# Attention query/key operands merged into one tile per head group, the score matmuls regrouped, and the buffer homes of the FFN left sums adapted

A Trainium2 kernel in Tile, reviewed for correctness before it was run.

## The reference

~~~python
import jax, jax.numpy as jnp
from jax import lax
import numpy as np
D_MODEL = 1024
BATCH = 1
SEQ = 256
DEPTH = 2
N_HEADS = 16
HEAD_DIM = 64
ATTN_DIM = N_HEADS * HEAD_DIM
ROT_DIM = HEAD_DIM // 4
ROPE_THETA = 500000.0
D_FF = 2816
FFN_RESIDUAL_WEIGHT = 0.5
N_A_LAYERS = DEPTH // 2
N_B_LAYERS = DEPTH - N_A_LAYERS
DILATION_PAIRS = ((128, 1), (512, 4), (2048, 16))
MOBA_BLOCK = 256
MOBA_TOPK = 3
MOBA_Q_CHUNK = 32
RMS_EPS = 1e-6
kernel_name = 'hybrid_dilated_moba_yoco'
def rmsnorm(x, g):
    xf = x.astype(jnp.float32)
    y = xf * lax.rsqrt(jnp.mean(xf * xf, axis=-1, keepdims=True) + RMS_EPS)
    return (y * g.astype(jnp.float32)).astype(x.dtype)
def swiglu(h, w_gate, w_up, w_down):
    return (jax.nn.silu(h @ w_gate) * (h @ w_up)) @ w_down
def partial_rotary(t, pos):
    half = ROT_DIM // 2
    inv_freq = ROPE_THETA ** (-jnp.arange(half, dtype=jnp.float32) / half)
    ang = pos.astype(jnp.float32)[:, None] * inv_freq[None, :]
    cos, sin = jnp.cos(ang), jnp.sin(ang)
    tf = t.astype(jnp.float32)
    x1, x2 = tf[..., :half], tf[..., half:ROT_DIM]
    out = jnp.concatenate([x1 * cos - x2 * sin, x1 * sin + x2 * cos, tf[..., ROT_DIM:]], axis=-1)
    return out.astype(t.dtype)
def dilated_branch(q, k, v, window, dil):
    B, H, S, Dh = q.shape
    blk = window // dil
    span = blk * dil
    s_pad = -(-S // span) * span
    L = s_pad // dil
    nb = L // blk
    def to_sub(t):
        t = jnp.pad(t, ((0, 0), (0, 0), (0, s_pad - S), (0, 0)))
        t = t.reshape(B, H, L, dil, Dh).transpose(0, 1, 3, 2, 4)
        return t.reshape(B, H, dil, nb, blk, Dh)
    qs, ks, vs = to_sub(q), to_sub(k), to_sub(v)
    def with_prev(t):
        prev = jnp.pad(t, ((0, 0), (0, 0), (0, 0), (1, 0), (0, 0), (0, 0)))[:, :, :, :-1]
        return jnp.concatenate([prev, t], axis=4)
    kk, vv = with_prev(ks), with_prev(vs)
    s = jnp.einsum('bhrnqd,bhrnkd->bhrnqk', qs, kk).astype(jnp.float32) * (HEAD_DIM ** -0.5)
    qi = jnp.arange(blk)[:, None]
    kj = jnp.arange(2 * blk)[None, :]
    diff = blk + qi - kj
    band = (diff >= 0) & (diff <= blk)
    has_prev = (jnp.arange(nb)[:, None, None] > 0) | (kj[None] >= blk)
    mask = band[None] & has_prev
    s = jnp.where(mask, s, -jnp.inf)
    m = jnp.max(s, axis=-1, keepdims=True)
    p = jnp.exp(s - m)
    l = jnp.sum(p, axis=-1, keepdims=True)
    o = jnp.einsum('bhrnqk,bhrnkd->bhrnqd', (p / l).astype(v.dtype), vv)
    lse = m + jnp.log(l)
    def from_sub(t):
        X = t.shape[-1]
        t = t.reshape(B, H, dil, L, X).transpose(0, 1, 3, 2, 4).reshape(B, H, s_pad, X)
        return t[:, :, :S]
    return from_sub(o), from_sub(lse)[..., 0]
def mixer_a(h, w_qkv, w_o, pos):
    B, S, _ = h.shape
    qkv = (h @ w_qkv).reshape(B, S, 3, N_HEADS, HEAD_DIM).transpose(2, 0, 3, 1, 4)
    q, k, v = partial_rotary(qkv[0], pos), partial_rotary(qkv[1], pos), qkv[2]
    outs, lses = [], []
    for window, dil in DILATION_PAIRS:
        o_i, lse_i = dilated_branch(q, k, v, window, dil)
        outs.append(o_i)
        lses.append(lse_i)
    wts = jax.nn.softmax(jnp.stack(lses, axis=0), axis=0)
    o = jnp.sum(wts[..., None] * jnp.stack(outs, axis=0).astype(jnp.float32), axis=0).astype(h.dtype)
    return o.transpose(0, 2, 1, 3).reshape(B, S, ATTN_DIM) @ w_o
def shared_kv(h_stream, kv_norm, kv_w, pos):
    B, S, _ = h_stream.shape
    hn = rmsnorm(h_stream, kv_norm)
    kv = (hn @ kv_w).reshape(B, S, 2, N_HEADS, HEAD_DIM).transpose(2, 0, 3, 1, 4)
    k, v = partial_rotary(kv[0], pos), kv[1]
    s_pad = -(-S // MOBA_BLOCK) * MOBA_BLOCK
    pad = ((0, 0), (0, 0), (0, s_pad - S), (0, 0))
    k_pad, v_pad = jnp.pad(k, pad), jnp.pad(v, pad)
    nb = s_pad // MOBA_BLOCK
    k_mean = jnp.mean(k_pad.reshape(B, N_HEADS, nb, MOBA_BLOCK, HEAD_DIM).astype(jnp.float32), axis=3)
    return k_pad, v_pad, k_mean.astype(k.dtype)
def mixer_b(h, w_q, w_o, k_pad, v_pad, k_mean, pos):
    B, S, _ = h.shape
    q = (h @ w_q).reshape(B, S, N_HEADS, HEAD_DIM).transpose(0, 2, 1, 3)
    q = partial_rotary(q, pos)
    nb = k_mean.shape[2]
    ksel = min(MOBA_TOPK, nb)
    k_blocks = k_pad.reshape(B, N_HEADS, nb, MOBA_BLOCK, HEAD_DIM)
    v_blocks = v_pad.reshape(B, N_HEADS, nb, MOBA_BLOCK, HEAD_DIM)
    n_chunks = S // MOBA_Q_CHUNK
    q_chunks = q.reshape(B, N_HEADS, n_chunks, MOBA_Q_CHUNK, HEAD_DIM).transpose(2, 0, 1, 3, 4)
    gather = jax.vmap(jax.vmap(lambda blocks, idx: blocks[idx]))
    scale = HEAD_DIM ** -0.5
    def chunk_attend(args):
        c, qc = args
        t = c * MOBA_Q_CHUNK + jnp.arange(MOBA_Q_CHUNK)
        own = (c * MOBA_Q_CHUNK) // MOBA_BLOCK
        gate = jnp.einsum('bhqd,bhnd->bhqn', qc, k_mean).astype(jnp.float32)
        gate = jnp.where(jnp.arange(nb) < own, gate, -jnp.inf)
        _, sel = lax.top_k(gate, ksel)
        valid = sel < own
        k_s = gather(k_blocks, sel)
        v_s = gather(v_blocks, sel)
        s_sel = jnp.einsum('bhqd,bhqnkd->bhqnk', qc, k_s).astype(jnp.float32) * scale
        s_sel = jnp.where(valid[..., None], s_sel, -jnp.inf).reshape(B, N_HEADS, MOBA_Q_CHUNK, ksel * MOBA_BLOCK)
        k_o = lax.dynamic_slice_in_dim(k_pad, own * MOBA_BLOCK, MOBA_BLOCK, axis=2)
        v_o = lax.dynamic_slice_in_dim(v_pad, own * MOBA_BLOCK, MOBA_BLOCK, axis=2)
        s_own = jnp.einsum('bhqd,bhkd->bhqk', qc, k_o).astype(jnp.float32) * scale
        causal = (own * MOBA_BLOCK + jnp.arange(MOBA_BLOCK))[None, :] <= t[:, None]
        s_own = jnp.where(causal, s_own, -jnp.inf)
        p = jax.nn.softmax(jnp.concatenate([s_sel, s_own], axis=-1), axis=-1).astype(qc.dtype)
        p_sel = p[..., :ksel * MOBA_BLOCK].reshape(B, N_HEADS, MOBA_Q_CHUNK, ksel, MOBA_BLOCK)
        p_own = p[..., ksel * MOBA_BLOCK:]
        return (jnp.einsum('bhqnk,bhqnkd->bhqd', p_sel, v_s)
                + jnp.einsum('bhqk,bhkd->bhqd', p_own, v_o))
    out = lax.map(chunk_attend, (jnp.arange(n_chunks), q_chunks))
    out = out.transpose(1, 0, 3, 2, 4).reshape(B, S, ATTN_DIM)
    return out @ w_o
def setup_inputs(seed: int = 0) -> dict:
    key = jax.random.key(seed)
    ks = jax.random.split(key, 18)
    f32 = jnp.float32
    def w(k, shape, fan_in):
        return jax.random.normal(k, shape, f32) * (fan_in ** -0.5)
    def gain(k, shape):
        return 1.0 + 0.02 * jax.random.normal(k, shape, f32)
    return {
        'x': jax.random.normal(ks[0], (BATCH, SEQ, D_MODEL), f32),
        'ffn1_norm': gain(ks[1], (DEPTH, D_MODEL)),
        'ffn1_w_gate': w(ks[2], (DEPTH, D_MODEL, D_FF), D_MODEL),
        'ffn1_w_up': w(ks[3], (DEPTH, D_MODEL, D_FF), D_MODEL),
        'ffn1_w_down': w(ks[4], (DEPTH, D_FF, D_MODEL), D_FF),
        'mix_norm': gain(ks[5], (DEPTH, D_MODEL)),
        'ffn2_norm': gain(ks[6], (DEPTH, D_MODEL)),
        'ffn2_w_gate': w(ks[7], (DEPTH, D_MODEL, D_FF), D_MODEL),
        'ffn2_w_up': w(ks[8], (DEPTH, D_MODEL, D_FF), D_MODEL),
        'ffn2_w_down': w(ks[9], (DEPTH, D_FF, D_MODEL), D_FF),
        'a_w_qkv': w(ks[10], (N_A_LAYERS, D_MODEL, 3 * ATTN_DIM), D_MODEL),
        'a_w_o': w(ks[11], (N_A_LAYERS, ATTN_DIM, D_MODEL), ATTN_DIM),
        'kv_norm': gain(ks[12], (D_MODEL,)),
        'kv_w': w(ks[13], (D_MODEL, 2 * ATTN_DIM), D_MODEL),
        'b_w_q': w(ks[14], (N_B_LAYERS, D_MODEL, ATTN_DIM), D_MODEL),
        'b_w_o': w(ks[15], (N_B_LAYERS, ATTN_DIM, D_MODEL), ATTN_DIM),
        'final_norm': gain(ks[16], (D_MODEL,)),
    }
def reference(x, ffn1_norm, ffn1_w_gate, ffn1_w_up, ffn1_w_down, mix_norm,
              ffn2_norm, ffn2_w_gate, ffn2_w_up, ffn2_w_down, a_w_qkv, a_w_o,
              kv_norm, kv_w, b_w_q, b_w_o, final_norm):
    pos = jnp.arange(x.shape[1], dtype=jnp.int32)
    h = x
    shared = None
    for layer in range(DEPTH):
        h = h + FFN_RESIDUAL_WEIGHT * swiglu(rmsnorm(h, ffn1_norm[layer]),
                                             ffn1_w_gate[layer], ffn1_w_up[layer], ffn1_w_down[layer])
        hn = rmsnorm(h, mix_norm[layer])
        if layer < N_A_LAYERS:
            h = h + mixer_a(hn, a_w_qkv[layer], a_w_o[layer], pos)
        else:
            j = layer - N_A_LAYERS
            h = h + mixer_b(hn, b_w_q[j], b_w_o[j], shared[0], shared[1], shared[2], pos)
        h = h + FFN_RESIDUAL_WEIGHT * swiglu(rmsnorm(h, ffn2_norm[layer]),
                                             ffn2_w_gate[layer], ffn2_w_up[layer], ffn2_w_down[layer])
        if layer == N_A_LAYERS - 1:
            shared = shared_kv(h, kv_norm, kv_w, pos)
    return rmsnorm(h, final_norm)
_drawn_inputs = setup_inputs
def setup_inputs(seed=0):
    import zlib
    import numpy as np
    out = dict(_drawn_inputs(seed))
    spreads = {}
    factors = {'ffn1_norm': 4.464,
     'mix_norm': 6.527,
     'ffn2_norm': 5.076,
     'kv_norm': 8.0,
     'final_norm': 2.859}
    for name, (base, spread) in spreads.items():
        noise = np.random.default_rng([zlib.crc32(name.encode()), seed]).standard_normal(out[name].shape)
        drawn = base * np.exp(spread * noise) if base else spread * noise
        out[name] = __import__('jax').numpy.asarray(drawn.astype(out[name].dtype))
    for name, factor in factors.items():
        out[name] = (out[name] * factor).astype(out[name].dtype)
    return out
~~~

## The kernel before

This version passed the check below.

Parts that the change does not touch are left out, as marked.

~~~python
from contextlib import ExitStack
import numpy as np
import concourse.bass as bass
import concourse.tile as tile
from concourse import mybir
from concourse.masks import make_identity
from concourse._compat import with_exitstack
F32 = mybir.dt.float32
F32R = mybir.dt.float32r
AF = mybir.ActivationFunctionType
ALU = mybir.AluOpType
P = 128
S = 256
NT = S // P
D = 1024
KD = D // P
F = 2816
KF = F // P
H = 16
DH = 64
HG = 4
NG = H // HG
ROT = 16
HALF = ROT // 2
Q = 32
LEAD = 4
EPS = 1e-6
SCALE = DH ** -0.5
BIG = 1e30
GAINS = [("ffn1_norm", 0), ("mix_norm", 0), ("ffn2_norm", 0), ("kv_norm", None),
         ("ffn1_norm", 1), ("mix_norm", 1), ("ffn2_norm", 1)]
LAST_O = ("o", H // 2 - 1)
GX = len(GAINS) * KD
HOMES = ("mk", "gf", "qkh", "qkh", "pT", "kx6", "kx4", "kx2", "kx0")
def shape_constants():
    inv = np.float32(500000.0) ** (-np.arange(HALF, dtype=np.float32) / np.float32(HALF))
    ang = np.arange(S, dtype=np.float32)[:, None] * inv.astype(np.float32)[None, :]
    cos, sin = np.cos(ang).astype(np.float32), np.sin(ang).astype(np.float32)
    rot = np.zeros((NT, P, 2, ROT), np.float32)
    for t in range(NT):
        c, s = cos[t * P:(t + 1) * P], sin[t * P:(t + 1) * P]
        rot[t, :, 0] = np.concatenate([c, c], axis=1)
        rot[t, :, 1] = np.concatenate([-s, s], axis=1)
    diff = np.arange(S)[:, None] - np.arange(S)[None, :]
    causal = diff >= 0
    count = np.zeros((S, S), np.float32)
    for window, dil in ((128, 1), (512, 4), (2048, 16)):
        count += causal & (diff <= window) & (diff % dil == 0)
    masks = np.zeros((2, P, 3 * P), np.float32)
    for i, c in enumerate((count, causal.astype(np.float32))):
        with np.errstate(divide="ignore"):
            m = np.where(c > 0, np.log(np.maximum(c, 1)) / SCALE, -BIG).astype(np.float32)
        masks[i, :, :P] = m[:P, :P]
        masks[i, :, P:] = m[P:]
    return rot, masks
@with_exitstack
def trunk(ctx: ExitStack, tc: tile.TileContext, a: dict, out: bass.AP):
    nc = tc.nc
    PS = bass.MemoryType.PSUM
    const = ctx.enter_context(tc.tile_pool(name="const", bufs=1))
    rawp = ctx.enter_context(tc.tile_pool(name="rawp", bufs=4))
    wp = ctx.enter_context(tc.tile_pool(name="wp", bufs=8))
    xp = ctx.enter_context(tc.tile_pool(name="xp", bufs=1))
    ap_ = ctx.enter_context(tc.tile_pool(name="ap", bufs=22))
    ep = ctx.enter_context(tc.tile_pool(name="ep", bufs=5))
    pp = ctx.enter_context(tc.tile_pool(name="pp", bufs=2))
    sp = ctx.enter_context(tc.tile_pool(name="sp", bufs=4))
    accp = ctx.enter_context(tc.tile_pool(name="accp", bufs=5, space=PS))
    trp = ctx.enter_context(tc.tile_pool(name="trp", bufs=3, space=PS))
    aside = ctx.enter_context(tc.tile_pool(name="aside", bufs=1, space=bass.MemoryType.DRAM))
    def atile(shape, dt=F32, name="a"):
        return ap_.tile(shape, dt, tag="a", name=name)
    def acc(name):
        return accp.tile([P, 512], F32, tag="acc", name=name)
    def flat(ap):
        return ap.rearrange("p c n -> p (c n)")
    def parts_of(hi, lo, src, scale=1.0, later=None):
        def rest():
            if isinstance(scale, float):
                return first, nc.vector.tensor_sub(lo, src, hi.bitcast(F32))
            return first, nc.vector.scalar_tensor_tensor(lo, src, scale, hi.bitcast(F32), op0=ALU.mult, op1=ALU.subtract)
        first = nc.scalar.activation(hi, src, AF.Copy, scale=scale)
        (later or (lambda call: call()))(rest)
    def etile(name, dt=F32):
        return ep.tile([P, S], dt, tag="e", name=name)
    def trt(name):
        return trp.tile([P, 512], F32, tag="tr", name=name)
    both = const.tile([P, GX + KD * S], F32, name="gains_hT")
    gT, hT = both[:, :GX], both[:, GX:].rearrange("p (k s) -> p k s", s=S)
    def load_x(engine, k, end):
        cols = slice(GX + k * S if k else 0, GX + end * S)
        engine.dma_start(both[:, cols], a["gains_xT"][:, cols])
    early = rawp.tile([P, 2, 2, 512], F32, tag="raw", name="raw_0")
# ... lines 94 to 101 left out
    mean = const.tile([P, 1], F32, name="mean")
    nc.vector.memset(mean, 1.0 / D)
    expo = const.tile([P, 1], F32, name="expo")
    nc.vector.memset(expo, -0.5)
    def table(func, after):
        scrap = sp.tile([P, 1], F32, tag="scrap", name="scrap")
        nc.scalar.activation(scrap, after, func, scale=0.0)
    table(AF.Silu, expo)
    ident = const.tile([P, P], F32, name="ident")
    make_identity(nc, ident)
    blocks_mean = const.tile([P, P], F32, name="blocks_mean")
    same = const.tile([P, Q], F32, name="same")
# ... lines 114 to 119 left out
    rot = const.tile([P, NT, 2, ROT], F32, name="rot")
    def load_mask(i):
        mask = xp.tile([P, 3 * P], F32, tag="mk", name=f"mask_{i}")
# ... lines 123 to 130 left out
    def unit(name, k, n, srcs, behind=()):
        raw = rawp.tile([P, k, n], F32, tag="raw", name=f"raw_{name}")
# ... lines 133 to 136 left out
        for j in range(0, k, 1024 // n):
            kk = min(1024 // n, k - j)
            wh = wp.tile([P, kk, n], F32R, tag="wh", name=f"wh_{name}_{j}")
            wl = wp.tile([P, kk, n], F32R, tag="wl", name=f"wl_{name}_{j}")
# ... lines 141 to 167 left out
    def gain(k, gi, name, tag="x"):
        if tag == "x":
            if k % 2 == 0:
                twos[name] = xp.tile([P, 2, 2, S], F32R, tag=f"xx{k // 2}", name=f"x_{name}_{k}")
            x = twos[name][:, k % 2]
        else:
            x = xp.tile([P, 2, S], F32R, tag=f"{tag}{k}", name=f"x_{name}_{k}")
# ... lines 175 to 179 left out
    class Norm:
        def __init__(self, gi, name):
            self.gi, self.name, self.x, self.late, self.col, self.row = gi, name, [], [], None, None
        def block(self, k):
            self.scale(k)
            self.square(k)
        def scale(self, k):
            self.x.append(gain(k, self.gi, self.name))
        def square(self, k):
            if k % 2:
                self.two_squares(k - 1)
        def two_squares(self, k):
# ... lines 192 to 197 left out
            if k == KD - 2:
                self.ss = sp.tile([P, S], F32, tag="ss", name=f"ss_{self.name}", bufs=1)
                nc.vector.tensor_add(self.ss, self.two[:, 0], self.two[:, 1])
        def finish(self):
# ... lines 202 to 204 left out
            v = sp.tile([P, NT], F32, tag="var", name=f"v_{self.name}")
            marks[self.name] = [nc.vector.tensor_scalar_add(v, ps[:, :NT], EPS)]
            r = sp.tile([P, NT], F32, tag="rms", name=f"c_{self.name}")
            nc.gpsimd.tensor_tensor(r, v, expo.to_broadcast([P, NT]), op=ALU.pow)
            self.col = [r[:, t:t + 1] for t in range(NT)]
        def fold(self):
            turned = etile(f"t_{self.name}")
            nc.vector.transpose(turned, self.ss)
            self.part = sp.tile([P, S // Q], F32, tag="part", name=f"part_{self.name}")
            nc.vector.tensor_reduce(self.part, turned.rearrange("p (c j) -> p c j", j=Q), axis=mybir.AxisListType.X,
                                    op=ALU.add)
        def gather(self):
            ps = trt(f"row_{self.name}")[:, :S // Q]
            nc.tensor.matmul(ps, blocks_mean, self.part, start=True, stop=True)
            v = sp.tile([P, S // Q], F32, tag="vars", name=f"w_{self.name}")
            marks[self.name] = [nc.vector.tensor_scalar_add(v, ps, EPS)]
            self.root = sp.tile([P, S // Q], F32, tag="root", name=f"d_{self.name}")
            nc.gpsimd.tensor_tensor(self.root, v, expo.to_broadcast([P, S // Q]), op=ALU.pow)
        def total(self):
            def small(n):
                return sp.tile([P, S // Q], F32, tag="small", name=f"{n}_{self.name}", bufs=6)
# ... lines 226 to 234 left out
        def rooted(self):
            self.root = sp.tile([P, S // Q], F32, tag="root", name=f"d_{self.name}")
            nc.gpsimd.tensor_tensor(self.root, self.var, expo.to_broadcast([P, S // Q]), op=ALU.pow)
        def columns(self):
            r = sp.tile([P, NT], F32, tag="rms", name=f"c_{self.name}")
# ... lines 240 to 248 left out
        def halved(self):
            half = sp.tile([P, NT], F32, tag="half", name=f"h_{self.name}")
# ... lines 251 to 253 left out
        def spread(self):
            self.row = sp.tile([P, S], F32, tag="row", name=f"r_{self.name}", bufs=1)
# ... lines 256 to 259 left out
    class Agenda:
        def __init__(self):
            self.now, self.calls = 0.0, []
        def after(self, wait, call, *args):
            self.calls.append((self.now + wait, call, args))
            self.calls.sort(key=lambda c: c[0])
        def soon(self, call):
            self.after(0.7, call)
        def run_next(self):
            at, call, args = self.calls.pop(0)
            self.now = max(self.now, at)
            call(*args)
        def run(self, steps):
            for cost in steps:
                if cost is None:
# ... lines 275 to 279 left out
    class Pieces:
        def __init__(self, specs, beside):
            self.specs, self.raws, self.parts, self.rest, self.behind = specs, [], [], [], None
            self.beside = list(beside)
        def load(self, u):
            while len(self.raws) <= min(u, len(self.specs) - 1):
                name, k, n, srcs = self.specs[len(self.raws)]
                raw = rawp.tile([P, k, n], F32, tag="raw", name=f"raw_{name}")
# ... lines 288 to 292 left out
        def split(self, i):
            end = 2 * len(self.specs)
            while len(self.parts) <= min(i, end - 1):
# ... lines 296 to 301 left out
                wh, wl = [wp.tile([P, k, n], F32R, tag=tag, name=f"{tag}_{name}_{j}") for tag in ("wh", "wl")]
# ... lines 303 to 313 left out
    def joined(ac, name, s=None):
# ... lines 315 to 317 left out
        return s
    def quarter_sums(x, hi, lo, name):
        q = atile([P, 4, P], name=f"q_{name}")
        x = x.rearrange("p a (t n) -> p (a t) n", n=P)
# ... lines 322 to 327 left out
    def ffn_blocks(name, wg, wu, norm, first=None, beside=(), sums=None, queue=()):
        blocks, pairs, rest = [], {}, []
        def weights(f, n):
            j = 2 * f + 2 * (n == "u")
            return unit(f"{name}_{n}{f}", KD, S, [(None, rows(wu if n == "u" else wg, 0, KD, f * P, S))], queue[j:j + 2])
        def both(f, pair):
            acs = [acc(f"{name}_{n}{f}") for n in "gu"]
            cols = slice(f % 2 * P, (f % 2 + 1) * P)
# ... lines 336 to 373 left out
        def opening():
# ... lines 375 to 387 left out
            for k in range(KD):
                if k % 2 == 0:
                    raws = rawp.tile([P, 2, 2, 512], F32, tag="raw", name=f"raw_{k}") if k else early
                raw = raws[:, k % 2]
                parts.append([wp.tile([P, 2, 512], F32R, tag=tag, name=f"{tag}_0_{k}") for tag in ("wh", "wl")])
                first(k)
                if k == 0:
                    for i, w in enumerate((wg, wu)):
                        nc.sync.dma_start(raw[:, i, S:], w[:P, S:512])
                    split(raw, 0, slice(0, S), 1)
                    split(raw, 0, slice(S, 512))
                else:
                    for i, w in enumerate((wg, wu)):
                        nc.sync.dma_start(raw[:, i], w[k * P:(k + 1) * P, :512])
                    split(raw, k, by=1 if k == 1 else 2)
# ... lines 403 to 406 left out
                if k == 0:
                    step((0, 1), k)
                    step((2, 3), k)
                elif k < KD - 2:
                    step(range(4), k)
            for i in range(4):
                step((i,), KD - 2, KD - 1)
                done.append(early_joined(i, acs[i]))
        if first is not None:
            opening()
        for f in range(4 if first is not None else 0, KF, 2):
            ws = [weights(f, n) for n in "gu"]
            if f == 0:
                acs = [[(trt if i and n == "u" else acc)(f"{name}_{n}{i}") for n in "gu"] for i in range(2)]
                for k, pair in enumerate(zip(*ws)):
                    for i in range(2):
                        for ac, (wh, wl) in zip(acs[i], pair):
                            cols = slice(i * P, (i + 1) * P)
                            products_t([ac], [[(wh[:, cols], wl[:, cols])]], norm.x[k:k + 1], k == 0, k == KD - 1)
                    while norm.late:
                        norm.late.pop(0)()
                    if k == KD - 3:
                        norm.no_product()
                done += [(i, *acs[i]) for i in range(2)]
                continue
            pair = ws
            for call in beside[f // 2 - 1:f // 2]:
                call()
            for i in (f, f + 1):
                acs = both(i, pair)
                close_all()
                done.append((i, *acs))
        while done:
            close_all()
        return blocks
    def left_sums(pairs, homes):
        sums = {}
        assert len(pairs) <= len(homes)
        for i, home in zip(pairs, homes):
            if home in ("mk", "gf"):
                parts = xp.tile([P, 2, 512], F32R, tag=home, name=f"left_{i}")
                sums[i] = (parts[:, 0], parts[:, 1])
            elif home in ("qkh", "qkl"):
                parts = ap_.tile([P, 2, 512], F32R, tag=home, name=f"left_{i}", bufs=2)
                sums[i] = (parts[:, 0], parts[:, 1])
            elif home == "pT":
                sums[i] = tuple(pp.tile([P, 512], F32R, tag=home, name=f"left_{i}_{j}") for j in range(2))
            else:
                sums[i] = tuple(xp.tile([P, 512], F32R, tag=f"{home[:2]}{int(home[2]) + j}", name=f"left_{i}_{j}")
                                for j in range(2))
        return sums
    latest = []
    class RightSums:
        def __init__(self, name, w, groups):
            self.kept, self.copies, self.moves = {}, [], []
            rows_of = w.rearrange("(i k p) (c n) -> k c p i n", k=2, p=P, n=512)
            for pairs in groups:
                m, step = len(pairs), max(pairs[-1] - pairs[0], 1)
                home = aside.tile([P, m, 4, 512], F32, tag=f"right_{name}{pairs[0]}", name=f"right_{name}{pairs[0]}")
                s00, s01, s10, s11 = [rows_of[k, c][:, pairs[0]:pairs[-1] + 1:step] for k in range(2) for c in range(2)]
                a, c, d, b = [home[:, :, j] for j in range(4)]
                self.copies += [(a, s00), (c, s11), (b, s11), (d, s10)]
                self.moves += [(a, s01), (c, s01), (b, a), (d, b)]
                self.kept.update({i: home[:, j] for j, i in enumerate(pairs)})
        def copy(self):
            if self.copies:
                with tc.issue_after(loads[-1].ins):
                    nc.sync.dma_start(*self.copies.pop(0))
        def add(self):
            if self.moves:
                to, of = self.moves.pop(0)
                nc.gpsimd.dma_start(to, of, accum_op=ALU.add)
        def paced(self):
            scrap = sp.tile([P, 1], F32, tag="scrap", name="scrap")
# ... lines 481 to 490 left out
    def together(*tables):
        calls = [dict(enumerate(t)) if not isinstance(t, dict) else t for t in tables]
        def run(f):
            for t in calls:
                if f in t:
                    t[f]()
        return [lambda f=f: run(f) for f in range(KF // 2)]
    def ffn(name, layer, which, norm, after, first=None, beside=(), homes=HOMES, fast=(), queue=(), kept={}, calls={}):
        wg, wu, wd = (a[f"ffn{which}_w_{n}"][layer] for n in ("gate", "up", "down"))
        sums = left_sums(fast, homes)
        blocks = ffn_blocks(name, wg, wu, norm, first, together(beside, calls), sums, queue)
        if which == 1:
            table(AF.Exp, blocks[-1][:, 0, 0:1].bitcast(F32))
        down(f"{name}_d", wd, blocks, sums, kept, norm.halved(), after)
    def quartered(name, w, acts, sums, kept, collected, tail=2):
# ... lines 506 to 508 left out
        begun = set()
        def add(n, ac, x, ws, last=False):
            product([ac], *x, [ws], n not in begun, last)
            begun.add(n)
        def split(n, src):
            k = src.shape[1]
            wh, wl = [wp.tile([P, k, 512], F32R, tag=tag, name=f"{tag}_{name}_{n}") for tag in ("wh", "wl")]
# ... lines 516 to 518 left out
        def load(i):
            raw = rawp.tile([P, 4, 512], F32, tag="raw", name=f"raw_{name}_{i}")
            if i in kept:
                nc.sync.dma_start(raw[:, :2], rows(w, 2 * i, 2, 0, 512))
                nc.sync.dma_start(raw[:, 2], w[(2 * i + 1) * P:(2 * i + 2) * P, 512:])
                right = rawp.tile([P, 4, 512], F32, tag="raw", name=f"raw_{name}_{i}r")
# ... lines 525 to 534 left out
            ac, bd = [xp.tile([P, 2, 512], F32, tag=f"xx{n + j}", name=f"sum_{name}_{i}{('ac', 'bd')[j]}") for j in range(2)]
# ... lines 536 to 542 left out
            return b11, b21, b22, ta, tc, tb, td
        def fast(i, ws):
            b11, b21, b22, ta, tc, tb, td = ws
            l7, l5, l6, l3 = [tuple(v[:, j * P:(j + 1) * P] for v in sums[i]) for j in range(4)]
# ... lines 547 to 615 left out
    def down_last(name, w, acts, sums, kept, h, cols, part, after):
# ... lines 617 to 621 left out
        for t in range(NT):
# ... lines 623 to 627 left out
            if t:
                end = close(1, 1, slice(S, 512), acc(f"dn_{name}_end")[:, :S])
                hc = h[1][1][:, S:]
                nc.vector.scalar_tensor_tensor(hc, end, cols[t], hc, op0=ALU.mult, op1=ALU.add)
                part(t, slice(512 + S, 1024), True)
            after(t)
    def out_t(name, pieces, base, blocks, norm, queue, tail=3):
        accs = [acc(f"ot_{name}_{i}") for i in range(KD // 2)]
        def step(i, k, ws):
            wh, wl = ws
            for j in range(2):
                d = slice((2 * i + j) * P, (2 * i + j + 1) * P)
                ac = accs[i][:, j * S:(j + 1) * S]
                hi, lo = blocks[k][:, 0, :], blocks[k][:, 1, :]
                nc.tensor.matmul(ac, wh[:, d], hi, start=k == 0 and j == 0, stop=False)
                nc.tensor.matmul(ac, wh[:, d], lo, start=False, stop=False)
                nc.tensor.matmul(ac, wl[:, d], hi, start=False, stop=k == KD - 1 and j == 1)
        for k in range(KD - tail):
            with queued(queue.get(k)):
# ... lines 647 to 655 left out
        for i in range(KD // 2):
            for k, ws in held:
                step(i, k, ws)
            for j in range(2):
                d = 2 * i + j
                nc.vector.tensor_add(hT[:, d, :], accs[i][:, j * S:(j + 1) * S], hT[:, d, :])
                norm.scale(d)
        for d in range(KD):
            norm.square(d)
    def rotate(v, t, name):
        n = v.shape[1]
        cs = rot[:, t, 0:1, :].to_broadcast([P, n, ROT])
        sn = rot[:, t, 1:2, :].to_broadcast([P, n, ROT])
        ta = sp.tile([P, n, ROT], F32, tag="rota", name=f"ra_{name}", bufs=2)
        tb = sp.tile([P, n, ROT], F32, tag="rotb", name=f"rb_{name}", bufs=2)
        nc.vector.tensor_mul(ta, v[:, :, :ROT], cs)
        nc.vector.tensor_mul(tb[:, :, :HALF], v[:, :, HALF:ROT], sn[:, :, :HALF])
        nc.vector.tensor_mul(tb[:, :, HALF:], v[:, :, :HALF], sn[:, :, HALF:])
        nc.vector.tensor_add(v[:, :, :ROT], ta, tb)
    def attention(agenda, operands, mask, name, blocks, idle):
        segs = [slice(t * P, t * P + (t + 1) * P) for t in range(NT)]
        owns = [slice(i * DH, (i + 1) * DH) for i in range(2)]
        sms, pTs, scaled = {}, {}, []
        def scores(pairs):
            (hi, lo), _ = operands(pairs[0] // (HG // 2))
            heads = [(p, i) for p in pairs for i in range(2)]
            ps = [(acc if n > 2 else trt)(f"s_{name}{p}_{i}") for n, (p, i) in enumerate(heads)]
            for t, seg in reversed(list(enumerate(segs))):
                for n, (q, k) in enumerate(((hi, hi), (hi, lo), (lo, hi))):
                    for to, (p, i) in zip(ps, heads):
                        b, own = p % (HG // 2), owns[i]
                        nc.tensor.matmul(to[:, seg], q[own, b, t, :],
                                         k[own, 2 + b].rearrange("p t n -> p (t n)")[:, :(t + 1) * P],
                                         start=n == 0, stop=n == 2)
            for n, (to, (p, i)) in enumerate(zip(ps, heads)):
                nm = sp.tile([P, NT], F32, tag="nm", name=f"nm_{name}{p}_{i}", bufs=8)
                ls = sp.tile([P, NT], F32, tag="ls", name=f"ls_{name}{p}_{i}", bufs=8)
                sm = sms[p, i] = atile([P, 3 * P], name=f"sm_{name}{p}_{i}")
                for t, seg in reversed(list(enumerate(segs))):
                    nc.vector.tensor_tensor_reduce(sm[:, seg], to[:, seg], mask[:, seg], scale=-SCALE, scalar=3e38,
                                                   op0=ALU.add, op1=ALU.min, accum_out=nm[:, t:t + 1])
                agenda.after(0.7 + 0.7 * n, soften, sm, nm, ls)
        def soften(sm, nm, ls):
            for t, seg in enumerate(segs):
                nc.scalar.activation(sm[:, seg], sm[:, seg], AF.Exp, bias=nm[:, t:t + 1], scale=-1.0,
                                     accum_out=ls[:, t:t + 1])
            agenda.after(1.3, scale, sm, ls)
        def scale(sm, ls):
            nc.vector.reciprocal(ls, ls)
            for t, seg in enumerate(segs):
                done = nc.gpsimd.tensor_scalar(sm[:, seg], sm[:, seg], ls[:, t:t + 1], None, op0=ALU.mult)
            scaled.append(done)
            with tc.issue_after(done.ins):
                for call in idle.get(len(scaled), ()):
                    call()
        def turn(p, i):
            tr = trt(f"pt_{name}{p}_{i}")[:, :3 * P]
            for n in range(3):
                nc.tensor.transpose(tr[:, n * P:(n + 1) * P], sms[p, i][:, n * P:(n + 1) * P], ident)
            pT = pTs[p, i] = pp.tile([P, 2, 3 * P], F32R, tag="pT", name=f"pT_{name}{p}_{i}")
            hi = nc.scalar.activation(pT[:, 0], tr, AF.Copy)
            def rest():
                marks[p] = [hi, nc.vector.tensor_sub(pT[:, 1], tr, pT[:, 0].bitcast(F32))]
            agenda.soon(rest)
        def values(p):
            g, b = divmod(p, HG // 2)
            po = acc(f"po_{name}{p}")
            s = etile(f"o_{name}{p}")
            vs = operands(g)[1]
            acs = [po[:, i * S:(i + 1) * S] for i in range(2)]
            for i, ac in enumerate(acs):
                pT = pTs[p, i]
                v0, v1 = [flat(v[:, 2 * b + i]) for v in vs]
                for n in range(2):
                    nc.tensor.matmul(ac, v0, pT[:, n, :S], start=n == 0, stop=False)
                for n in range(2):
                    nc.tensor.matmul(ac[:, P:], v1, pT[:, n, S:], start=False, stop=n == 1)
            for own, ac in zip(owns, acs):
                nc.scalar.activation(s[own], ac[DH:], AF.Copy)
            agenda.soon(lambda: close(p, s, acs))
        def close(p, s, acs):
            for own, ac in zip(owns, acs):
                nc.vector.tensor_add(s[own], ac[:DH], s[own])
            x = atile([P, 2, S], F32R, name=f"oT_{name}{p}")
            def split():
                parts_of(x[:, 0], x[:, 1], s, later=lambda low: agenda.soon(lambda: marks.update({("o", p): low()})))
            agenda.soon(split)
            agenda.after(1.5, arrived, x)
        def arrived(x):
            blocks.append(x)
# ... lines 746 to 748 left out
    def mixer(name, segs, plan, wo, mask, after, queue={}, beside=(), idle={}):
        n = HG * DH
        blocks, heads, qks, vss = [], {}, {}, {}
        specs = []
        for i, (norm, x, parts) in enumerate(segs):
            ends = [0]
            for part in parts:
                ends.append(ends[-1] + part[3])
            for k0 in range(0, KD, 4):
                specs.append((f"{''.join(part[0] for part in parts)}{name}{i}_{k0}", 4, ends[-1],
                              [(slice(at, at + c), rows(w, k0, 4, c0, c)) for at, (_, w, c0, c, _) in zip(ends, parts)]))
        base = 2 * len(specs)
        specs += [(f"{name}o_{u}", 2, D, [(None, rows(wo, 2 * u, 2, 0, D))]) for u in range(KD // 2)]
        pieces = Pieces(specs, beside)
        agenda = Agenda()
        def column(norm):
            if norm is segs[0][0]:
                norm.finish()
            else:
                norm.no_product()
            pieces.behind = norm.name
        for norm in {id(norm): norm for norm, _, _ in segs}.values():
            for i in range(len(norm.late)):
                agenda.after(1.5 + 0.5 * i, lambda norm=norm: norm.late.pop(0)())
            if norm.col is None:
                agenda.after(8.7 if norm is segs[0][0] else 14.0, column, norm)
        scores, turn, values = attention(agenda, lambda g: (qks[g], vss.get(g)), mask, name, blocks, idle)
        def turns(p):
            for i in range(2):
                turn(p, i)
        def turn_in(g, t):
            if t == 0:
                qks[g] = [ap_.tile([P, 4, NT, P], F32R, tag=f"qk{i}", name=f"qk{i}_{name}{g}", bufs=2) for i in "hl"]
            tr = trt(f"qt_{name}{g}_{t}")
            for i, kind in enumerate("qk"):
                s = heads[kind, g, t].rearrange("p a b -> p (a b)")
                for k in range(2):
                    at = (2 * i + k) * P
                    nc.tensor.transpose(tr[:, at:at + P], s[:, k * P:(k + 1) * P], ident)
            parts_of(*[x[:, :, t, :] for x in qks[g]], tr.rearrange("p (k n) -> p k n", n=P), later=agenda.soon)
            if t == NT - 1:
                for wait, step, p in plan[g]:
                    agenda.after(wait, {"s": scores, "t": turns, "v": values}[step], p)
        def evacuate(i, t, r, ac, parts):
            at, turned = 0, []
            wide = sum(c for kind, _, _, c, _ in parts if kind != "v")
            if wide:
                rt = atile([P, wide // DH, DH], name=f"rt_{name}{i}_{t}")
                nc.scalar.activation(flat(rt), ac[:, :wide], AF.Copy, scale=r)
                agenda.soon(lambda: rotate(rt, t, f"{name}{i}_{t}"))
            for kind, _, _, c, first in parts:
                for j in range(c // n):
                    src = ac[:, at:at + n]
                    if kind == "v":
                        v = atile([P, HG, 2, DH], F32R, name=f"vs_{name}{first + j}_{t}")
                        vss.setdefault(first + j, []).append(v)
                        parts_of(v[:, :, 0], v[:, :, 1], src.rearrange("p (j d) -> p j d", d=DH), r, later=agenda.soon)
                    else:
                        heads[kind, first + j, t] = rt[:, at // DH:at // DH + HG]
                        turned.append(first + j)
                    at += n
            for g in sorted(set(turned)):
                if ("q", g, t) in heads and ("k", g, t) in heads:
                    agenda.after(4.4 - 0.8 * t if i == 0 else 3.2, turn_in, g, t)
        def projections():
            for i, (norm, x, parts) in enumerate(segs):
                acs = [acc(f"{''.join(part[0] for part in parts)}_{name}{i}_{t}") for t in range(NT)]
                for k0 in range(0, KD, 4):
                    for t in range(NT):
# ... lines 818 to 821 left out
                        if k0 + 4 == KD:
                            agenda.after(0.6 if norm.col is None else 0.0,
                                         lambda t=t, i=i, norm=norm, ac=acs[t], parts=parts:
                                         evacuate(i, t, norm.col[t], ac, parts))
        agenda.run(projections())
        agenda.run(out_t(f"{name}o", pieces, base, blocks, after, queue))
    def first(k):
        if k % 2 == 0:
            load_x(nc.sync, k, k + 2 if k else 1)
        n0.scale(k)
    n0, n1, n2 = Norm(0, "n0"), Norm(1, "n1"), Norm(2, "n2")
    n3, n5, n6 = Norm(4, "n3"), Norm(5, "n5"), Norm(6, "n6")
    f10, f20, f11, f21 = [RightSums(name, w, groups) for name, w, groups in (
        ("f10_d", a["ffn1_w_down"][0], ((1, 3), (5, 7))),
        ("f20_d", a["ffn2_w_down"][0], ((1, 3), (5, 7))),
        ("f11_d", a["ffn1_w_down"][1], ((1, 3), (5, 7))),
        ("f21_d", a["ffn2_w_down"][1], ((1, 2), (4, 5), (7, 8))))]
    calls_f10 = spaced([(at, f10) for at in (2, 2, 3, 3, 4, 4, 5, 5)], [(at, f10) for at in (3, 4, 5, 6, 7, 8, 9, 9)])
    ffn("f10", 0, 1, n0, n1, first, fast=(1, 2, 3, 4, 5, 6, 7), kept=f10.kept, calls=calls_f10)
    nc.sync.dma_start(rot, a["rot"].rearrange("t p c n -> p t c n"))
    mask = load_mask(0)
    xs = n1.xs()
    w, n = a["a_w_qkv"][0], HG * DH
    qk = [(n1, xs, [("q", w, g * n, n, g), ("k", w, H * DH + g * n, n, g)]) for g in range(NG)]
    v = [(n1, xs, [("v", w, 2 * H * DH + g * n, 2 * n, g)]) for g in (0, 2)]
    def steps(g, first, *at):
        return [(first, "s", (2 * g, 2 * g + 1))] + [(wait, step, 2 * g + i)
                                                     for wait, step, i in zip(at, "tvtv", (0, 0, 1, 1))]
    def ending(at, apart=2.6):
        return [(at + apart * i + wait, step, 4 + i) for i in range(4) for wait, step in ((0.0, "t"), (2.3, "v"))]
    mixer("a", [qk[0], v[0], qk[1], qk[2], qk[3], v[1]],
          [steps(0, 3.0, 11.0, 14.5, 16.5, 19.3), steps(1, 3.0, 11.0, 13.8, 16.5, 19.3), steps(2, 4.0),
           [(3.4, "s", (6, 7))] + ending(8.4)],
          a["a_w_o"][0], mask, n2, {3: 4, 4: 5}, beside=[lambda: None] * 2 + [f20.copy] * 12, idle={4: [f20.add] * 2, 8: [f20.add], 12: [f20.add], 16: [f20.add] * 3})
    calls_f20 = spaced([(at, f11) for at in range(4, 8)], [(1, f20)] + [(at, f11) for at in range(6, 10)])
    ffn("f20", 0, 2, n2, n3, fast=(1, 2, 3, 4, 5, 6, 7, 8), queue=(6, 7) + (LAST_O,) * 6, kept=f20.kept, calls=calls_f20)
    kx = []
    calls_f11 = spaced([(at, f11) for at in range(1, 5)], [(at, f11) for at in range(2, 10, 2)])
    ffn("f11", 1, 1, n3, n5, homes=HOMES[:5]+("qkl","qkl"), fast=(1, 2, 3, 4, 5, 6, 7),
        beside=[lambda k=k: kx.append(gain(k, 3, "kx", "kx")) for k in range(KD)], kept=f11.kept, calls=calls_f11)
    mask = load_mask(1)
    xkv, xq = by_token(kx), n5.xs()
    wq, wkv = a["b_w_q"][0], a["kv_w"]
    kv = [(n3, xkv, [("k", wkv, g * n, n, g), ("v", wkv, H * DH + g * n, n, g)]) for g in range(2)]
    q = [(n5, xq, [("q", wq, g * n, 2 * n, g)]) for g in (0, 2)]
    k2, v2 = [(n3, xkv, [(kind, wkv, c0 + 2 * n, 2 * n, 2)]) for kind, c0 in (("k", 0), ("v", H * DH))]
    mixer("b", [kv[0], q[0], kv[1], k2, q[1], v2],
          [steps(0, 3.0, 11.0, 13.8, 17.0, 19.8), steps(1, 4.0, 12.4, 15.2, 17.9, 20.7), [],
           steps(2, 2.2) + [(6.4, "s", (6,)), (8.5, "s", (7,))] + ending(10.9, 2.45)],
          a["b_w_o"][0], mask, n6, beside=[lambda: None] * 2 + [f21.copy] * 12, idle={4: [f21.add], 8: [f21.add] * 2, 16: [f21.add] * 3})
    gfin = xp.tile([P, D], F32, tag="gf", name="gfin")
    nc.sync.dma_start(gfin, a["final_norm"].rearrange("(o d) -> o d", o=1).to_broadcast([P, D]))
    calls_f21 = spaced([], [(at, f21) for at in range(1, 7)])
    sums = left_sums((1, 2, 3, 4, 5, 6, 7, 8), ("mk", "kx4", "kx6", "qkh", "qkh", "pT","qkl","qkl"))
    h = [[xp.tile([P, 512], F32, tag=f"kx{2 * t + c}", name=f"h_{t}_{c}") for c in range(2)] for t in range(NT)]
    def turn_h(t, c):
        tr = trt(f"h_{t}_{c}")
        for k in range(4):
            nc.tensor.transpose(tr[:, k * P:(k + 1) * P], hT[:, 4 * c + k, t * P:(t + 1) * P], ident)
        nc.scalar.activation(h[t][c], tr, AF.Copy)
    turns = [lambda t=t, c=c: turn_h(t, c) for t in range(NT) for c in range(2)]
    blocks = ffn_blocks("f21", a["ffn2_w_gate"][1], a["ffn2_w_up"][1], n6, beside=together([lambda: None] + turns, calls_f21), sums=sums,
                        queue=(4, 5, 6, 7) + (LAST_O,) * 4)
    parts = [[], []]
    outs = [[None, None] for t in range(NT)]
    def finish_part(t, cols, last=False):
        n = cols.stop - cols.start
        part = sp.tile([P, 1], F32, tag="ssqf", name=f"ssq_{t}_{cols.start}", bufs=5)
# ... lines 890 to 892 left out
        if last:
            nc.vector.tensor_tensor_reduce(junk, src, src, scale=1.0 / D, scalar=total(t), op0=ALU.mult, op1=ALU.add,
                                           accum_out=part)
            parts[t] = [part]
        else:
            nc.scalar.activation(junk, src, AF.Square, scale=D ** -0.5, accum_out=part)
            parts[t].append(part)
        if o == 0:
            outs[t][c] = atile([P, 512], name=f"out_{t}_{c}")
        nc.vector.tensor_mul(outs[t][c][:, o:o + n], src, gfin[:, cols])
    def total(t):
        v = sp.tile([P, 1], F32, tag="varf", name=f"var_{t}")
        nc.gpsimd.tensor_scalar(v, parts[t][0], parts[t][1], EPS, op0=ALU.add, op1=ALU.add)
        for part in parts[t][2:]:
            nc.gpsimd.tensor_tensor(v, v, part, op=ALU.add)
        return v
    def finish(t):
        v = total(t) if len(parts[t]) > 1 else parts[t][0]
        r = sp.tile([P, 1], F32, tag="rmsf", name=f"rms_{t}")
        nc.gpsimd.tensor_tensor(r, v, expo, op=ALU.pow)
        if t == 0:
            for c in range(2):
                nc.scalar.activation(outs[t][c], outs[t][c], AF.Copy, scale=r)
                nc.sync.dma_start(out[0, :P, c * 512:(c + 1) * 512], outs[t][c])
            return
        first, own, rest, left = outs[t][1][:, :S], outs[t][0][:, :384], outs[t][1][:, S:], outs[t][0][:, 384:]
        nc.scalar.activation(own, own, AF.Copy, scale=r)
        for part in (first, left, rest):
            nc.vector.tensor_scalar_mul(part, part, r)
# ... lines 922 to 924 left out
_INS = ["ffn1_w_gate", "ffn1_w_up", "ffn1_w_down", "ffn2_w_gate", "ffn2_w_up", "ffn2_w_down",
        "a_w_qkv", "a_w_o", "kv_w", "b_w_q", "b_w_o", "final_norm"]
def kernel(**inputs):
    import concourse.bacc as bacc
    from concourse.bass_utils import run_bass_kernel_spmd
    nc = bacc.Bacc("TRN2", target_bir_lowering=False, num_devices=1, dynamic_dma_scratch_size=1024)
    rot, masks = shape_constants()
    x = np.asarray(inputs["x"])[0]
# ... lines 933 to 937 left out
    for name, v in [(n, inputs[n]) for n in _INS] + [("gains_xT", gains_xT), ("rot", rot), ("masks", masks)]:
        v = np.ascontiguousarray(v)
        arrays[f"in_{name}_dram"] = v
        args[name] = nc.dram_tensor(f"in_{name}_dram", v.shape, mybir.dt.from_np(v.dtype), kind="ExternalInput").ap()
    out = nc.dram_tensor("out_0_dram", (1, S, D), F32, kind="ExternalOutput").ap()
# ... lines 943 to 947 left out
~~~

## The change

The high and low float32r parts of the turned queries and keys move into one tile per head group, so that a single matmul can stream both key parts against the high query part. For the first token block, high·high and high·low are written together into two 128-column blocks of the score bank. Low·high is then added onto the first block, and VectorE folds the other block in together with the mask. The FFN left sums that borrowed the old query/key slots now take halves of the merged slots, and one score step in the first mixer is scheduled slightly earlier.

~~~diff
--- before.py
+++ after.py
@@ -30,9 +30,9 @@
 GAINS = [("ffn1_norm", 0), ("mix_norm", 0), ("ffn2_norm", 0), ("kv_norm", None),
          ("ffn1_norm", 1), ("mix_norm", 1), ("ffn2_norm", 1)]
 LAST_O = ("o", H // 2 - 1)
 GX = len(GAINS) * KD
-HOMES = ("mk", "gf", "qkh", "qkh", "pT", "kx6", "kx4", "kx2", "kx0")
+HOMES = ("mk", "gf", "qk", "qk", "pT", "kx6", "kx4", "kx2", "kx0")
 def shape_constants():
     inv = np.float32(500000.0) ** (-np.arange(HALF, dtype=np.float32) / np.float32(HALF))
     ang = np.arange(S, dtype=np.float32)[:, None] * inv.astype(np.float32)[None, :]
     cos, sin = np.cos(ang).astype(np.float32), np.sin(ang).astype(np.float32)
@@ -439,16 +439,19 @@
         while done:
             close_all()
         return blocks
     def left_sums(pairs, homes):
-        sums = {}
+        sums, halves = {}, []
         assert len(pairs) <= len(homes)
         for i, home in zip(pairs, homes):
             if home in ("mk", "gf"):
                 parts = xp.tile([P, 2, 512], F32R, tag=home, name=f"left_{i}")
                 sums[i] = (parts[:, 0], parts[:, 1])
-            elif home in ("qkh", "qkl"):
-                parts = ap_.tile([P, 2, 512], F32R, tag=home, name=f"left_{i}", bufs=2)
+            elif home == "qk":
+                if not halves:
+                    both = ap_.tile([P, 2, 2, 512], F32R, tag=home, name=f"left_{i}", bufs=2)
+                    halves += [both[:, 0], both[:, 1]]
+                parts = halves.pop(0)
                 sums[i] = (parts[:, 0], parts[:, 1])
             elif home == "pT":
                 sums[i] = tuple(pp.tile([P, 512], F32R, tag=home, name=f"left_{i}_{j}") for j in range(2))
             else:
@@ -676,24 +679,33 @@
         segs = [slice(t * P, t * P + (t + 1) * P) for t in range(NT)]
         owns = [slice(i * DH, (i + 1) * DH) for i in range(2)]
         sms, pTs, scaled = {}, {}, []
         def scores(pairs):
-            (hi, lo), _ = operands(pairs[0] // (HG // 2))
+            qk, _ = operands(pairs[0] // (HG // 2))
             heads = [(p, i) for p in pairs for i in range(2)]
             ps = [(acc if n > 2 else trt)(f"s_{name}{p}_{i}") for n, (p, i) in enumerate(heads)]
-            for t, seg in reversed(list(enumerate(segs))):
-                for n, (q, k) in enumerate(((hi, hi), (hi, lo), (lo, hi))):
-                    for to, (p, i) in zip(ps, heads):
-                        b, own = p % (HG // 2), owns[i]
-                        nc.tensor.matmul(to[:, seg], q[own, b, t, :],
-                                         k[own, 2 + b].rearrange("p t n -> p (t n)")[:, :(t + 1) * P],
-                                         start=n == 0, stop=n == 2)
+            for n, (q, k) in enumerate(((0, 0), (0, 1), (1, 0))):
+                for to, (p, i) in zip(ps, heads):
+                    b, own = p % (HG // 2), owns[i]
+                    nc.tensor.matmul(to[:, segs[1]], qk[own, q, b, 1], qk[own, k, 2 + b].rearrange("p t n -> p (t n)"),
+                                     start=n == 0, stop=n == 2)
+            for to, (p, i) in zip(ps, heads):
+                b, own = p % (HG // 2), owns[i]
+                nc.tensor.matmul(to.rearrange("p (t n) -> p t n", n=P)[:, 0::3], qk[own, 0, b, 0], qk[own, :, 2 + b, 0],
+                                 start=True, stop=False)
+            for to, (p, i) in zip(ps, heads):
+                b, own = p % (HG // 2), owns[i]
+                nc.tensor.matmul(to[:, segs[0]], qk[own, 1, b, 0], qk[own, 0, 2 + b, 0], start=False, stop=True)
             for n, (to, (p, i)) in enumerate(zip(ps, heads)):
                 nm = sp.tile([P, NT], F32, tag="nm", name=f"nm_{name}{p}_{i}", bufs=8)
                 ls = sp.tile([P, NT], F32, tag="ls", name=f"ls_{name}{p}_{i}", bufs=8)
                 sm = sms[p, i] = atile([P, 3 * P], name=f"sm_{name}{p}_{i}")
                 for t, seg in reversed(list(enumerate(segs))):
-                    nc.vector.tensor_tensor_reduce(sm[:, seg], to[:, seg], mask[:, seg], scale=-SCALE, scalar=3e38,
+                    beside = mask[:, seg]
+                    if t == 0:
+                        beside = sm[:, seg]
+                        nc.vector.tensor_add(beside, to[:, 3 * P:], mask[:, seg])
+                    nc.vector.tensor_tensor_reduce(sm[:, seg], to[:, seg], beside, scale=-SCALE, scalar=3e38,
                                                    op0=ALU.add, op1=ALU.min, accum_out=nm[:, t:t + 1])
                 agenda.after(0.7 + 0.7 * n, soften, sm, nm, ls)
         def soften(sm, nm, ls):
             for t, seg in enumerate(segs):
@@ -777,16 +789,16 @@
             for i in range(2):
                 turn(p, i)
         def turn_in(g, t):
             if t == 0:
-                qks[g] = [ap_.tile([P, 4, NT, P], F32R, tag=f"qk{i}", name=f"qk{i}_{name}{g}", bufs=2) for i in "hl"]
+                qks[g] = ap_.tile([P, 2, 4, NT, P], F32R, tag="qk", name=f"qk_{name}{g}", bufs=2)
             tr = trt(f"qt_{name}{g}_{t}")
             for i, kind in enumerate("qk"):
                 s = heads[kind, g, t].rearrange("p a b -> p (a b)")
                 for k in range(2):
                     at = (2 * i + k) * P
                     nc.tensor.transpose(tr[:, at:at + P], s[:, k * P:(k + 1) * P], ident)
-            parts_of(*[x[:, :, t, :] for x in qks[g]], tr.rearrange("p (k n) -> p k n", n=P), later=agenda.soon)
+            parts_of(*[qks[g][:, i, :, t, :] for i in range(2)], tr.rearrange("p (k n) -> p k n", n=P), later=agenda.soon)
             if t == NT - 1:
                 for wait, step, p in plan[g]:
                     agenda.after(wait, {"s": scores, "t": turns, "v": values}[step], p)
         def evacuate(i, t, r, ac, parts):
@@ -849,16 +861,16 @@
                                                      for wait, step, i in zip(at, "tvtv", (0, 0, 1, 1))]
     def ending(at, apart=2.6):
         return [(at + apart * i + wait, step, 4 + i) for i in range(4) for wait, step in ((0.0, "t"), (2.3, "v"))]
     mixer("a", [qk[0], v[0], qk[1], qk[2], qk[3], v[1]],
-          [steps(0, 3.0, 11.0, 14.5, 16.5, 19.3), steps(1, 3.0, 11.0, 13.8, 16.5, 19.3), steps(2, 4.0),
+          [steps(0, 3.0, 11.0, 14.5, 16.5, 19.3), steps(1, 3.0, 11.0, 13.8, 16.5, 19.3), steps(2, 3.0),
            [(3.4, "s", (6, 7))] + ending(8.4)],
           a["a_w_o"][0], mask, n2, {3: 4, 4: 5}, beside=[lambda: None] * 2 + [f20.copy] * 12, idle={4: [f20.add] * 2, 8: [f20.add], 12: [f20.add], 16: [f20.add] * 3})
     calls_f20 = spaced([(at, f11) for at in range(4, 8)], [(1, f20)] + [(at, f11) for at in range(6, 10)])
     ffn("f20", 0, 2, n2, n3, fast=(1, 2, 3, 4, 5, 6, 7, 8), queue=(6, 7) + (LAST_O,) * 6, kept=f20.kept, calls=calls_f20)
     kx = []
     calls_f11 = spaced([(at, f11) for at in range(1, 5)], [(at, f11) for at in range(2, 10, 2)])
-    ffn("f11", 1, 1, n3, n5, homes=HOMES[:5]+("qkl","qkl"), fast=(1, 2, 3, 4, 5, 6, 7),
+    ffn("f11", 1, 1, n3, n5, homes=HOMES[:5]+("qk","qk"), fast=(1, 2, 3, 4, 5, 6, 7),
         beside=[lambda k=k: kx.append(gain(k, 3, "kx", "kx")) for k in range(KD)], kept=f11.kept, calls=calls_f11)
     mask = load_mask(1)
     xkv, xq = by_token(kx), n5.xs()
     wq, wkv = a["b_w_q"][0], a["kv_w"]
@@ -871,9 +883,9 @@
           a["b_w_o"][0], mask, n6, beside=[lambda: None] * 2 + [f21.copy] * 12, idle={4: [f21.add], 8: [f21.add] * 2, 16: [f21.add] * 3})
     gfin = xp.tile([P, D], F32, tag="gf", name="gfin")
     nc.sync.dma_start(gfin, a["final_norm"].rearrange("(o d) -> o d", o=1).to_broadcast([P, D]))
     calls_f21 = spaced([], [(at, f21) for at in range(1, 7)])
-    sums = left_sums((1, 2, 3, 4, 5, 6, 7, 8), ("mk", "kx4", "kx6", "qkh", "qkh", "pT","qkl","qkl"))
+    sums = left_sums((1, 2, 3, 4, 5, 6, 7, 8), ("mk", "kx4", "kx6", "qk", "qk", "pT","qk","qk"))
     h = [[xp.tile([P, 512], F32, tag=f"kx{2 * t + c}", name=f"h_{t}_{c}") for c in range(2)] for t in range(NT)]
     def turn_h(t, c):
         tr = trt(f"h_{t}_{c}")
         for k in range(4):
~~~

## The check

The check is the build for the chip, then a run in the instruction-level simulator with its race detector on. The run must end, and the outputs must be finite and agree with the reference within bounds. The ways it can end:

A. it passes
B. a data race: two accesses to the same memory (SBUF, PSUM or DRAM) that nothing orders, a PSUM bank conflict among them
C. a semaphore race: a wait that different increments can meet, or an increment or clear that is not ordered with a wait and can change what the wait sees
D. deadlock or hang: instructions wait on each other for ever, whether the build finds the cycle, the simulator stops, or the run times out
E. NaN or inf turns up in an output or on the way
F. wrong values: finite, but they differ from the reference by more than the check allows
G. a read of memory that was never written or still holds another tile's data, or an access out of bounds
H. the build refuses the kernel: no space, an operand or instruction that the hardware rules do not allow, or a check of the builder such as low-precision accumulation
I. the chip stops the program with an error

## The review, before the run

**SBUF space.** The old tags `qkh` and `qkl` each held two buffers of 4·2·128·4 = 4096 bytes per partition. The new `qk` tag holds two of 8192 bytes. Both come to 16 KiB, and the left-sum tile `[P, 2, 2, 512]` is also 8192 bytes, so nothing grows.

**Left sums.** `halves` is filled only when empty and popped once per home.
- In `HOMES`, entries three and four share one tile.
- In f11 the homes are mk, gf, qk, qk, pT, qk, qk, which gives two tiles, all four halves used.
- In f21, positions four and five share one tile and seven and eight the other.

No phase asks for more than two `qk` tiles. Previously f11 and f21 filled both slots of both tags, so the wait on the neighbouring mixer is the same. The local name `both` does not disturb the outer tile, which other functions read.

**Slots in the mixers.** Each group takes one `qk` slot and frees it after its last scores, as the pair of tags did. Group 2 waits for group 0 and group 3 for group 1. No earlier scores depend on a later group's tile.

**Score bank: written bits.** This deserves the most work.
- Columns 128–383 get three matmuls with `start=n == 0, stop=n == 2`, finished first.
- The next matmul has `start=True` and writes `[:, 0::3]` of four 128-column blocks, which are columns 0–127 and 384–511.
- By the Trainium skill's PSUM page, that start clears bits over the whole bank but leaves data. The finished columns keep their sums, as in the old order.
- The bits of blocks 0 and 3 are then set, so low·high with `start=False` adds onto block 0. No other start enters that bank in between.

Block 0 holds hh + lh and block 3 holds hl. Block 3 never receives `stop=True`. `values` already reads the first half of each accumulator without one, and `out_t` does the same, so this is harmless.

**Matmul shapes.** The moving operand `qk[own, :, 2 + b, 0]` is `[64, 2, 128]` and the output is `[128, 2, 128]`. That is 256 columns inside one bank. The stationary operand is `[64, 128]`. Stepped slices whose span is not a multiple of the step already occur in `RightSums` (1:4:2). The float32r operand with two free dimensions and a stepped PSUM output is the least familiar form here, and the place that deserves the least trust. No rule in the notes forbids it.

**VectorE step.** For `t == 0`, `tensor_add(beside, to[:, 3 * P:], mask[:, seg])` writes `sm[:, 0:128]`. The reduce then reads `to[:, seg]` and `beside` and overwrites the same addresses element for element. Each instruction has one PSUM input. Tile orders the same-engine dependence on `sm`. All PE writes to a bank precede its VectorE reads in the code, and Tile tracks PSUM by bank.

**Numerics.** The sum is hh + lh + (hl + mask), the same three products as before. Masked entries stay near −1e30, scale to about 1.25e29 and exponentiate to zero. The row minimum is still taken over the complete sum.

**Writes of the merged tile.** `parts_of(*[qks[g][:, i, :, t, :] ...])` writes high from ScalarE and low from VectorE 0.7 later. The earliest score step is 2.2 after `turn_in`, so the low part always precedes the scores in program order. No visible use still unpacks `qks[g]` as a pair.

**Agenda change.** `steps(2, 3.0)` moves the scores of pairs 4 and 5 ahead by 1.0.
- They take three `tr` tiles and one `acc`, while the running projection holds two accumulators of five and `values` one.
- Rough counting of live `a` tiles near that time gives about 16 of 22. A cycle between `sm` and `tr` slots therefore does not close.
- The accumulating DMA triggered at the twelfth scaled block is the fourth move. It needs only the first four copies, which are issued well before.

Chances: A 89%, B 1%, C 0.5%, D 3%, E 0.5%, F 2%, G 1%, H 2.5%, I 0.5%.
Forecast: A

## The result

The version passed the check. It also gave the right result on a Trainium2 chip.

## Which parts matter

Each of these was run through the same check:

- the change without its part at lines 443 to 450 (from `sums = {}`) of the kernel before: was refused by the build ("IndexError: string index out of range /   line 849, in trunk: ffn("f10", 0, 1, n0, n1, first, fast=(1, 2, 3, 4, 5, 6, 7), kept=f10.kept, calls=calls_f10) /   line 500, in ffn: sums = left_sums(fast, homes)")
- the change without its part at lines 680 to 695 (from `(hi, lo), _ = operands(pairs[0] // (HG // 2))`) of the kernel before: was refused by the build ("ValueError: too many values to unpack (expected 2) /   line 829, in mixer: agenda.run(projections()) /   line 279, in run: self.run_next()")

## Why

The build, the simulated run and the race detector all passed, and the chip gave the right result. Four places carried the risk.

**Written bits in the score bank.** Per bank, the code first issues three matmuls into `to[:, segs[1]]` (columns 128 to 383) with `start=n == 0, stop=n == 2`. Only then comes the matmul on `to.rearrange("p (t n) -> p t n", n=P)[:, 0::3]` with `start=True`, and last the one into `to[:, segs[0]]` with `start=False`.

The Trainium skill's page on PSUM says that a start clears the written bits of the whole bank but leaves its data. Columns 128 to 383 are complete by then and lose nothing. The start sets bits again on columns 0 to 127 and 384 to 511, so low·high adds onto block 0.

Three slips would break this (none run):
- The stepped matmul placed between the three wide ones would make the next wide matmul overwrite its partial sum.
- `start=True` on the last matmul would replace high·high by low·high.
- `0::2` would land on columns 256 to 383 and destroy finished scores.

**Which product is in which block.** The merged tile is `[P, 2, 4, NT, P]`, with high at index 0 and low at index 1. The moving operand `qk[own, :, 2 + b, 0]` streams high keys, then low keys. Block 0 receives high·high and block 3 receives high·low. Both blocks are fully written before VectorE reads them.

**The fold on VectorE.** `nc.vector.tensor_add(beside, to[:, 3 * P:], mask[:, seg])` has one PSUM input, and so has the `tensor_tensor_reduce` after it. Adding the two PSUM blocks in one instruction would break the rule, on the same skill page, of one PSUM tensor input per VectorE instruction. The reduce reads `sm[:, seg]`, which the add wrote, and overwrites it at the same addresses. Tile's dependence on `sm` orders the two. All three products still reach the minimum taken into `nm`.

**Slots.** Two `qk` buffers of 8192 bytes replace two tags of two 4096-byte buffers, 16 KiB in both versions. In `left_sums`, `halves` fills only when empty and is popped once per `qk` home. f10 and f20 therefore take one tile each, and f11 and f21 take two each. A fresh tile for every `qk` home would have asked for four in f11 from two slots (not run).

**What the partial runs decide.** Both were refused by the build, so they show coupling and no numbers. With the old `left_sums`, the home `"qk"` falls through to `int(home[2])`, hence "IndexError: string index out of range". With the old score code, `(hi, lo), _ = operands(...)` tries to unpack one merged tile as a pair, hence "ValueError: too many values to unpack (expected 2)". The `qk` home names had to change together with the branch in `left_sums`, and the merged `qks[g]` together with its reader in `scores`.

**What stays open.** No run isolates the stepped output, the VectorE fold or `steps(2, 3.0)`. The output error and the run time are not shown, so neither the margin within the bounds nor any gain in speed is settled. That no slot wait closes into a cycle after the earlier score step is shown by the pass, not by an exact count.

## On a chip

A simulator pass alone would leave open whether the silicon handles written bits the same way for a float32r matmul with a stepped output. The skill's PSUM page reports that a strided output sets bits only on the columns it addresses, without naming float32r. Here the chip run shown gave the right result, which settles the result for that run.

## The review in hindsight

The forecast was right. The deciding step was the walk through the score bank in code order: the wide group finishes, the stepped matmul's `start=True` clears bits but not data, and low·high then adds onto block 0. Two further steps dealt with other possible faults: checking that each VectorE instruction has one PSUM input, and counting `halves` per FFN against two `qk` slots.

One step was weaker than it reads. The line "Rough counting of live `a` tiles near that time gives about 16 of 22" is an estimate, yet "A cycle between `sm` and `tr` slots therefore does not close" is drawn from it as a conclusion. The pass bears the conclusion out, but not through that estimate.

The stepped float32r output was named as the place deserving the least trust, and it held in the simulator and on the chip.

## What to carry to other kernels

When two accumulation groups that each begin with `start=True` share a PSUM bank and quadrants, list the matmuls in issue order and check that one group is finished before the other's start, because a start clears the written bits of the whole bank in the quadrants it writes and leaves the data outside its own output. When an accumulator is split over two blocks to be summed later, keep each VectorE instruction to one PSUM input. When two tiles merge into one, follow every reader and every tag string: both partial runs here failed at build time, one on an old tag branch and one on an old unpacking.
